# A change to a kernel

A Trainium2 kernel in Tile. Each change is traced through the code before it is run; then its result is given, and at the end why.

## The inputs

From the reference program:

~~~python
D_MODEL = 1024
BATCH = 1
SEQ = 1024
DEPTH = 2
N_A = DEPTH // 2
N_B = DEPTH - N_A
HEAD_DIM = 64
MIX_WIDTH = D_MODEL
MEM_LEN = 256
MEM_HEADS = 4
MEM_WIDTH = MEM_HEADS * HEAD_DIM
MAIN_WIDTH = MIX_WIDTH - MEM_WIDTH
POOL_WINDOWS = (2, 4, 8, 16)
POOL_GROUPS = len(POOL_WINDOWS)
POOL_GROUP_DIM = MAIN_WIDTH // POOL_GROUPS
SWA_Q_HEADS = MAIN_WIDTH // HEAD_DIM
SWA_KV_HEADS = 4
SWA_GROUP = SWA_Q_HEADS // SWA_KV_HEADS
KV_WIDTH = 2 * SWA_KV_HEADS * HEAD_DIM
MEM_KV_WIDTH = 2 * MEM_WIDTH
WINDOW = 128
BLOCK = 128
D_FF = 4 * D_MODEL
EPS = 1e-6
kernel_name = "yoco_pool_swa_sink_hybrid"
_drawn_inputs = setup_inputs
def setup_inputs(seed: int = 0) -> dict:
    key = jax.random.key(seed)
    ks = jax.random.split(key, 20)
    f32 = jnp.float32
    def nrm(k, shape, scale):
        return jax.random.normal(k, shape, f32) * scale
    def gain(k, shape):
        return 1.0 + 0.02 * jax.random.normal(k, shape, f32)
    return {
        "x": nrm(ks[0], (BATCH, SEQ, D_MODEL), 1.0),
        "mem": nrm(ks[1], (BATCH, MEM_LEN, D_MODEL), 1.0),
        "norm_mix": gain(ks[2], (DEPTH, D_MODEL)),
        "w_in": nrm(ks[3], (DEPTH, D_MODEL, MIX_WIDTH), D_MODEL ** -0.5),
        "pool_w": nrm(ks[4], (N_A, POOL_GROUPS, POOL_GROUP_DIM, POOL_GROUP_DIM), POOL_GROUP_DIM ** -0.5),
        "pool_scale": gain(ks[5], (N_A, MAIN_WIDTH)),
        "kv_norm": gain(ks[6], (D_MODEL,)),
        "w_kv": nrm(ks[7], (D_MODEL, KV_WIDTH), D_MODEL ** -0.5),
        "k_norm": gain(ks[8], (HEAD_DIM,)),
        "q_norm": gain(ks[9], (N_B, HEAD_DIM)),
        "sinks": nrm(ks[10], (N_B, SWA_Q_HEADS), 0.5),
        "mem_norm": gain(ks[11], (DEPTH, D_MODEL)),
        "w_mem_kv": nrm(ks[12], (DEPTH, D_MODEL, MEM_KV_WIDTH), D_MODEL ** -0.5),
        "mem_q_norm": gain(ks[13], (DEPTH, HEAD_DIM)),
        "mem_k_norm": gain(ks[14], (DEPTH, HEAD_DIM)),
        "w_out": nrm(ks[15], (DEPTH, MIX_WIDTH, D_MODEL), MIX_WIDTH ** -0.5),
        "norm_mlp": gain(ks[16], (DEPTH, D_MODEL)),
        "w_up": nrm(ks[17], (DEPTH, D_MODEL, D_FF), D_MODEL ** -0.5),
        "w_down": nrm(ks[18], (DEPTH, D_FF, D_MODEL), D_FF ** -0.5),
    }
def setup_inputs(seed=0):
    import zlib
    import numpy as np
    out = dict(_drawn_inputs(seed))
    spreads = {}
    factors = {'norm_mix': 3.985,
     'pool_scale': 4.198,
     'kv_norm': 8.0,
     'k_norm': 8.0,
     'q_norm': 8.0,
     'sinks': 200.0,
     'mem_norm': 8.0,
     'mem_q_norm': 8.0,
     'mem_k_norm': 8.0,
     'norm_mlp': 2.696}
    for name, (base, spread) in spreads.items():
        noise = np.random.default_rng([zlib.crc32(name.encode()), seed]).standard_normal(out[name].shape)
        drawn = base * np.exp(spread * noise) if base else spread * noise
        out[name] = __import__('jax').numpy.asarray(drawn.astype(out[name].dtype))
    for name, factor in factors.items():
        out[name] = (out[name] * factor).astype(out[name].dtype)
    return out
~~~

## The kernel

This version passes the check below. Parts that the changes do not touch are left out, as marked.

~~~python
from contextlib import ExitStack
import concourse.bass as bass
import concourse.tile as tile
from concourse import mybir
from concourse.masks import make_identity
from concourse._compat import with_exitstack
F32 = mybir.dt.float32
F32R = mybir.dt.float32r
AF = mybir.ActivationFunctionType
ALU = mybir.AluOpType
AX = mybir.AxisListType
PSUM = bass.MemoryType.PSUM
DRAM = bass.MemoryType.DRAM
P = 128
D = 1024
S = 1024
HALF = 512
NK = D // P
NT = S // P
DFF = 4096
FB = 512
NFB = DFF // FB
MEMLEN = 256
NH = 12
EPS = 1e-6
FAR = 3.0e38
@with_exitstack
def kernel_body(
    ctx: ExitStack,
# ... lines 30 to 50 left out
):
    nc = tc.nc
    x2, mem2, out2 = x[0], mem[0], out[0]
    def pool(name, bufs, **kw):
        return ctx.enter_context(tc.tile_pool(name=name, bufs=bufs, **kw))
    cst = pool("cst", 1)
    hp = pool("hp", 8)
    xp = pool("xp", 16)
    gp = pool("gp", 10)
    wp = pool("wp", 4)
    rawp = pool("rawp", 2)
    hrp = pool("hrp", 2)
    sp = pool("sp", 2)
    ysp = pool("ysp", 2)
    ptp = pool("ptp", 4)
    tp = pool("tp", 4)
    rbp = pool("rbp", 2)
    mkp = pool("mkp", 1)
    sm = pool("sm", 2)
    dr = pool("dr", 1, space=DRAM)
    mmps = pool("mmps", 3, space=PSUM)
    trps = pool("trps", 2, space=PSUM)
    sps = pool("sps", 2, space=PSUM)
    pvps = pool("pvps", 1, space=PSUM)
    def h_tile(shape=None, dtype=F32):
        return hp.tile(shape or [P, S], dtype, tag="h", name="h")
    def g_tile(shape=None, dtype=F32):
        return gp.tile(shape or [P, S], dtype, tag="g", name="g")
    def x_tile(shape=None, dtype=F32R):
        return xp.tile(shape or [P, 2, HALF], dtype, tag="x", name="x")
    def t_tile(shape=None):
        return tp.tile(shape or [P, HALF], F32, tag="t", name="t")
    def y_tile(shape=None):
        return ysp.tile(shape or [P, HALF], F32, tag="ys", name="ys")
    def s_tile():
        return sp.tile([P, 6, 256], F32, tag="s", name="s")
    def mm_tile():
        return mmps.tile([P, HALF], F32, tag="mm", name="mm")
    def tr_tile():
        return trps.tile([P, HALF], F32, tag="tr", name="tr")
    def small(n, tag):
        return sm.tile([P, n], F32, tag=tag, name=tag)
    ident = cst.tile([P, P], F32, name="ident")
    make_identity(nc, ident)
    ones = cst.tile([P, 1], F32, name="ones")
    nc.gpsimd.memset(ones, 1.0)
    ones_row = cst.tile([1, P], F32, name="ones_row")
    nc.gpsimd.memset(ones_row, 1.0)
    blk2 = cst.tile([P, 2], F32, name="blk2")
    nc.gpsimd.memset(blk2, 0.0)
    nc.gpsimd.memset(blk2[0:64, 0:1], 1.0)
    nc.gpsimd.memset(blk2[64:P, 1:2], 1.0)
    mhalf = cst.tile([P, 16], F32, name="mhalf")
    nc.gpsimd.memset(mhalf, -0.5)
    invcnt = cst.tile([P, 4, 16], F32, name="invcnt")
    for wi in range(4):
        w = 2 << wi
        for t in range(w):
            nc.gpsimd.memset(invcnt[:, wi, t:(t + 1) if t < w - 1 else 16], 1.0 / (t + 1))
    dist = cst.tile([P, 256], F32, name="dist")
    nc.gpsimd.iota(dist, pattern=[[-1, 256]], base=P, channel_multiplier=1,
                   allow_small_or_imprecise_dtypes=True)
    for sgn in range(2):
        nc.gpsimd.affine_select(out=dist, in_=dist, compare_op=ALU.is_ge, fill=FAR,
                                base=P if sgn == 0 else -1, pattern=[[-1 if sgn == 0 else 1, 256]],
                                channel_multiplier=1 if sgn == 0 else -1)
    vec_rows = t_tile()[0:68, 0:P]
    for r0, ap in ((0, norm_mix), (16, norm_mlp), (40, mem_norm)):
        nc.scalar.dma_start(out=vec_rows[r0:r0 + 16, :], in_=ap.rearrange("l (k p) -> (l k) p", p=P))
    nc.scalar.dma_start(out=vec_rows[32:40, :], in_=kv_norm.rearrange("(k p) -> k p", p=P))
    nc.scalar.dma_start(out=vec_rows[56:62, :], in_=pool_scale.rearrange("l (k p) -> (l k) p", p=P))
    for half in range(2):
        cs = slice(64 * half, 64 * half + 64)
        nc.scalar.dma_start(out=vec_rows[62:63, cs], in_=k_norm.rearrange("(a d) -> a d", a=1))
        nc.scalar.dma_start(out=vec_rows[63:64, cs], in_=q_norm)
        nc.scalar.dma_start(out=vec_rows[64:66, cs], in_=mem_q_norm)
        nc.scalar.dma_start(out=vec_rows[66:68, cs], in_=mem_k_norm)
    sink_row = cst.tile([1, NH], F32, name="sink_row")
    nc.scalar.dma_start(out=sink_row, in_=sinks)
    active, waiting = [], []
    def spawn(gen, delay=0.0):
        active.append([delay, gen])
    def step(task):
        try:
            task[0] = next(task[1])
            return True
        except StopIteration:
            return False
    def tick(us):
        for task in list(active):
            task[0] -= us
            if task[0] <= 0 and not step(task):
                active.remove(task)
        while waiting and len(active_tiles()) < 2:
            task = [0.0, waiting.pop(0), True]
            active.append(task)
            if not step(task):
                active.remove(task)
            break
    def launch(tiles, delay):
        def run():
            waiting.extend(tiles)
            return
            yield
        spawn(run(), delay)
    def active_tiles():
        return [t for t in active if len(t) == 3]
    def drain(tiles_too=True):
        while active or (tiles_too and waiting):
            tick(0.65)
    def split(src, dst, gain=None):
        hi, lo = dst[:, 0], dst[:, 1]
        if gain is None:
            nc.scalar.activation(hi, src, AF.Copy)
            nc.vector.tensor_tensor(lo, src, hi.bitcast(F32), op=ALU.subtract)
        else:
            nc.scalar.activation(hi, src, AF.Copy, scale=gain)
            nc.vector.scalar_tensor_tensor(lo, src, gain, hi.bitcast(F32), op0=ALU.mult, op1=ALU.subtract)
    def fetch_unit(srcs, nk):
        raw = rawp.tile([P, nk, P], F32, tag="raw", name="raw")
        for cs, ap in srcs:
            nc.sync.dma_start(out=raw[:, :, cs], in_=ap.rearrange("(k p) n -> p k n", p=P))
        return raw
    def load_unit(srcs, nk, gain=None):
        return split_unit(fetch_unit(srcs, nk), nk, gain)
    def split_unit(raw, nk, gain=None):
        parts = []
        for k0 in range(0, nk, 4):
            n = min(4, nk - k0)
            r = raw[:, k0:k0 + n, :]
            if gain is not None:
                nc.gpsimd.tensor_tensor(
                    r, r, gain[:, k0:k0 + n].rearrange("p (k o) -> p k o", o=1).broadcast_to([P, n, P]), op=ALU.mult)
            w = wp.tile([P, 2, 4, P], F32R, tag="w", name="w")
            split(r, w[:, :, 0:n, :])
            parts.append(w)
        return lambda k, s: parts[k // 4][:, s, k % 4, :]
    ALL = slice(0, P)
    def mm3(ps, wsel, asel, ks, us=0.65):
        n = len(ks)
        for i, k in enumerate(ks):
            w0, w1 = wsel(k, 0), wsel(k, 1)
            a0, a1 = asel(k, 0), asel(k, 1)
            nc.tensor.matmul(ps, w0, a0, start=i == 0, stop=False)
            nc.tensor.matmul(ps, w0, a1, start=False, stop=False)
            nc.tensor.matmul(ps, w1, a0, start=False, stop=i == n - 1)
            tick(us)
    def transpose4(dst_ps, srcs):
        for i, s in enumerate(srcs):
            nc.tensor.transpose(dst_ps[:, i * P:(i + 1) * P], s, ident)
    def rows_of(col, j0):
        ps = tr_tile()
        transpose4(ps, [col[:, j0 + j:j0 + j + 1].broadcast_to([P, P]) for j in range(4)])
        return ps
    class Norm:
        def __init__(self, rows=True):
            self.rows = rows
            self.acc = [None, None]
            self.col = sm.tile([P, NT], F32, tag="rstd", name="rstd")
            self.r2 = sm.tile([P, NT], F32, tag="rstd2", name="rstd2")
            self.rowb = [None, None]
        def add(self, hf, src):
            if self.acc[hf] is None:
                self.acc[hf] = t_tile()
                nc.scalar.activation(self.acc[hf], src, AF.Square)
            else:
                sq = t_tile()
                nc.scalar.activation(sq, src, AF.Square)
                nc.gpsimd.tensor_tensor(self.acc[hf], self.acc[hf], sq, op=ALU.add)
        def finish(self, hf):
            def run():
                yield 2.5
                ps = tr_tile()
                for j in range(4):
                    nc.tensor.matmul(ps[:, j:j + 1], self.acc[hf][:, j * P:(j + 1) * P], ones, start=True, stop=True)
                yield from self.from_sum(hf, ps[:, 0:4])
            spawn(run())
        def from_sum(self, hf, ss):
            v = small(4, "v4")
            nc.vector.tensor_scalar(v, ss, 1.0 / D, EPS, op0=ALU.mult, op1=ALU.add)
            c = self.col[:, 4 * hf:4 * hf + 4]
            nc.gpsimd.tensor_tensor(c, v, mhalf[:, 0:4], op=ALU.pow)
            r2 = self.r2[:, 4 * hf:4 * hf + 4]
            nc.vector.scalar_tensor_tensor(r2, c, 1.0 / 64, c, op0=ALU.mult, op1=ALU.mult)
            if self.rows:
                yield 2.0
                ps = rows_of(self.col, 4 * hf)
                self.rowb[hf] = rbp.tile([P, HALF], F32, tag="rb", name="rb")
                nc.scalar.activation(self.rowb[hf], ps, AF.Copy)
    def hs(hf):
        return slice(hf * HALF, (hf + 1) * HALF)
    hd = [dr.tile([P, S], F32, name=f"hd{n}") for n in range(NK)]
    h = [None] * NK
    xs = [[None] * NK, [None] * NK]
    def xsel(hf):
        return lambda k, s: xs[hf][k][:, s]
    def load_x(nrm, between):
# ... lines 248 to 257 left out
        for hf in range(2):
            tk = toks[4 * hf:4 * hf + 4]
            for n in range(NK):
                ps = mm_tile() if n % 2 else sps.tile([P, HALF], F32, tag="sps", name="sps")
# ... lines 262 to 273 left out
        def finish():
            for hf in range(2):
                for j in range(4):
                    t = 4 * hf + j
                    nc.scalar.activation(toks[t], toks[t], AF.Square, accum_out=xsum[:, t:t + 1])
                    yield 1.2
                yield from nrm.from_sum(hf, xsum[:, 4 * hf:4 * hf + 4])
        return finish
    memT = []
    def load_mem():
# ... lines 284 to 293 left out
        nc.vector.tensor_scalar(mv_, msum, 1.0 / D, EPS, op0=ALU.mult, op1=ALU.add)
        mrs = small(2, "mrs")
        nc.gpsimd.tensor_tensor(mrs, mv_, mhalf[:, 0:2], op=ALU.pow)
        for j in range(2):
            nc.vector.tensor_scalar(mtok[j], mtok[j], mrs[:, j:j + 1], None, op0=ALU.mult)
        memT.extend(g_tile([P, 4, MEMLEN]) for _ in range(2))
        for kk in range(4):
            ps = tr_tile()
            transpose4(ps, [mtok[j][:, (2 * kk + i) * P:(2 * kk + i + 1) * P] for i in range(2) for j in range(2)])
            nc.vector.tensor_copy(memT[kk // 2][:, 2 * (kk % 2):2 * (kk % 2) + 2, :],
                                  ps.rearrange("p (a m) -> p a m", a=2))
    memkv_d = dr.tile([P, 1024], F32, name="memkv_d")
    def mem_layer(l, alloc):
        kv = g_tile() if l == 1 else mkp.tile([P, 1024], F32, tag="mk", name="mk")
        ms = []
        for kk in range(4):
            m = alloc([P, 2, 2, MEMLEN], F32R)
            for i in range(2):
                k = 2 * kk + i
                split(memT[k // 4][:, k % 4, :], m[:, :, i, :], g_mem[l][:, k:k + 1])
            ms.append(m)
        def asel(k, s):
            return ms[k // 2][:, s, k % 2, :]
        def k_tail(u, y):
            sq = t_tile([P, MEMLEN])
            nc.gpsimd.tensor_tensor(sq, y, y, op=ALU.mult)
            yield 1.0
            st = tr_tile()
            for j in range(2):
                nc.tensor.matmul(st[:, 2 * j:2 * j + 2], sq[:, j * P:(j + 1) * P], blk2, start=True, stop=True)
            v = small(4, "v4")
            nc.vector.tensor_scalar(v, st[:, 0:4], 1.0 / 64, EPS, op0=ALU.mult, op1=ALU.add)
            r = small(4, "r4")
            nc.gpsimd.tensor_tensor(r, v, mhalf[:, 0:4], op=ALU.pow)
            rb = t_tile([P, 4, 64])
            nc.vector.tensor_copy(rb, r.rearrange("p (a o) -> p a o", o=1).broadcast_to([P, 4, 64]))
            yield 2.0
            bp = tr_tile()
            for j in range(2):
                nc.tensor.transpose(bp[:, j * P:(j + 1) * P],
                                    rb[:, 2 * j:2 * j + 2, :].rearrange("p a o -> p (a o)"), ident)
            nc.vector.scalar_tensor_tensor(kv[:, u * MEMLEN:(u + 1) * MEMLEN], y, kg[:, 1 + l:2 + l],
                                           bp[:, 0:MEMLEN], op0=ALU.mult, op1=ALU.mult)
        def v_tail(u, y):
            yield 0.7
            bp = tr_tile()
            for j in range(2):
                nc.tensor.transpose(bp[:, j * P:(j + 1) * P], y[:, j * P:(j + 1) * P], ident)
            dst = kv[:, 512:1024].rearrange("p (j f) -> p j f", j=2)[:, :, (u - 2) * P:(u - 1) * P]
            nc.vector.tensor_copy(dst, bp[:, 0:MEMLEN].rearrange("p (j f) -> p j f", j=2))
        for u in range(4):
            wsel = load_unit([(ALL, w_mem_kv[l][:, u * P:(u + 1) * P])], NK)
            ps = mm_tile()[:, 0:MEMLEN]
            mm3(ps, wsel, asel, range(NK), 0.33)
            y = y_tile([P, MEMLEN])
            nc.scalar.activation(y, ps, AF.Copy)
            task = [0.0, (k_tail if u < 2 else v_tail)(u, y)]
            step(task)
            active.append(task)
        return kv
    def mem_queries(l, u, nrm, rm, q, raw=None, late=0.0):
        if raw is None:
            raw = fetch_unit([(ALL, w_in[l][:, 768 + u * P:768 + (u + 1) * P])], NK)
        wsel = split_unit(raw, NK, g_mix[l])
        for hf in range(2):
            ps = mm_tile()
            mm3(ps, wsel, xsel(hf), range(NK))
            nc.scalar.activation(q[:, hs(hf)], ps, AF.Copy)
            spawn(head_stats(q[:, hs(hf)], hf, nrm, rm[:, 4 * hf:4 * hf + 4, 2 * u:2 * u + 2]), late)
    def begin(gen):
        task = [0.0, gen]
        if step(task):
            active.append(task)
    def head_stats(y, hf, nrm, dst):
# ... lines 368 to 370 left out
        st = tr_tile()
# ... lines 372 to 374 left out
        v = sm.tile([P, 4, 2], F32, tag="hv", name="hv")
        r2b = nrm.r2[:, 4 * hf:4 * hf + 4].rearrange("p (j a) -> p j a", a=1).broadcast_to([P, 4, 2])
        rb = nrm.col[:, 4 * hf:4 * hf + 4].rearrange("p (j a) -> p j a", a=1).broadcast_to([P, 4, 2])
        nc.vector.tensor_tensor(v, sv, r2b, op=ALU.mult)
        nc.vector.tensor_scalar(v, v, EPS, None, op0=ALU.add)
        pw = sm.tile([P, 4, 2], F32, tag="hpw", name="hpw")
        nc.gpsimd.tensor_tensor(pw, v, mhalf[:, 0:8].rearrange("p (j a) -> p j a", a=2), op=ALU.pow)
        nc.vector.tensor_tensor(dst, pw, rb, op=ALU.mult)
    def pt_from(i, ps):
        pt = ptp.tile([P, 3 * P], F32, tag="pt", name="pt")
        if i % 2:
            nc.scalar.activation(pt[:, 0:ps.shape[1]], ps, AF.Copy)
        else:
            nc.vector.tensor_copy(pt[:, 0:ps.shape[1]], ps)
        return pt
    def mem_attn(n, kv, mq, rm, od):
        ts = slice(n * P, (n + 1) * P)
        sums = small(4, "msums")
        s = s_tile()
        for e in range(2):
            ln = slice(64 * e, 64 * e + 64)
            s_ps = sps.tile([P, 2, 256], F32, tag="sps", name="sps")
            for j in range(2):
                nc.tensor.matmul(s_ps[:, j, :], mq[j][ln, ts], kv[ln, j * MEMLEN:(j + 1) * MEMLEN],
                                 start=True, stop=True)
            m = small(2, "mm2")
            nc.vector.tensor_reduce(m, s_ps, axis=AX.X, op=ALU.max)
            nm = small(2, "nm2")
            nc.vector.scalar_tensor_tensor(nm, m, -1.0, rm[:, n, e::2], op0=ALU.mult, op1=ALU.mult)
            for j in range(2):
                nc.scalar.activation(s[:, 2 * e + j, :], s_ps[:, j, :], AF.Exp, bias=nm[:, j:j + 1],
                                     scale=rm[:, n, 2 * j + e:2 * j + e + 1],
                                     accum_out=sums[:, 2 * e + j:2 * e + j + 1])
        rinv = small(4, "mrinv")
        nc.vector.reciprocal(rinv, sums)
        for i in range(4):
            nc.gpsimd.tensor_scalar(s[:, i, :], s[:, i, :], rinv[:, i:i + 1], 1.0, op0=ALU.mult, op1=ALU.mult)
        yield 5.0
        pts = {}
        for e in range(2):
            ps = tr_tile()
            transpose4(ps, [s[:, 2 * e + j, b * P:(b + 1) * P] for j in range(2) for b in range(2)])
            for j in range(2):
                pts[e, j] = pt_from(j, ps[:, 2 * j * P:2 * (j + 1) * P])
        yield 1.3
        pv = pvps.tile([P, 3, P], F32, tag="pv", name="pv")
        for j in range(2):
            for b in range(2):
                for e in range(2):
                    c0 = 512 + b * 256 + (2 * j + e) * 64
                    nc.tensor.matmul(pv[64 * e:64 * e + 64, j, :], kv[:, c0:c0 + 64],
                                     pts[e, j][:, b * P:(b + 1) * P], start=b == 0, stop=b == 1)
        o = hrp.tile([P, HALF], F32, tag="hr", name="hr")[:, 0:3 * P].rearrange("p (a t) -> p a t", t=P)
        nc.scalar.activation(o[:, 0:2, :], pv[:, 0:2, :], AF.Copy)
        hf, c = n // 4, slice((n % 4) * P, (n % 4 + 1) * P)
        nc.sync.dma_start(out=od[hf][:, 0:2, c], in_=o[:, 0:2, :])
    def remix(od, i, hf, alloc=t_tile):
        t = alloc([P, HALF])
        nc.sync.dma_start(out=t, in_=od[hf][:, i, :])
        m = x_tile()
        split(t, m)
        return m
    def mlp(l, nrm, evac_last):
        def up(b, u, hid):
            wsel = load_unit([(ALL, w_up[l][:, b * FB + u * P:b * FB + (u + 1) * P])], NK)
            for hf in range(2):
                ps = mm_tile()
                mm3(ps, wsel, xsel(hf), range(NK))
                r = t_tile()
                nc.vector.scalar_tensor_tensor(r, ps, 0.0, nrm.rowb[hf], op0=ALU.max, op1=ALU.mult)
                nc.scalar.activation(r, r, AF.Square)
                g = g_tile([P, 2, HALF], F32R)
                split(r, g)
                hid[hf][u] = g
        def down(b, hid):
            for n2 in range(NK // 2):
                raw = rawp.tile([P, 4, 2 * P], F32, tag="raw", name="raw")
                nc.sync.dma_start(out=raw, in_=w_down[l][b * FB:(b + 1) * FB, n2 * 256:(n2 + 1) * 256]
                                  .rearrange("(k p) n -> p k n", p=P))
                for i in range(2):
# ... lines 455 to 472 left out
    def reload(n, hf):
        t = hrp.tile([P, HALF], F32, tag="hr", name="hr")
        nc.sync.dma_start(out=t, in_=hd[n][:, hs(hf)])
        return t
    def after_mix(n, hf, nrm, gain):
        src = h[n][:, hs(hf)]
        xs[hf][n] = x_tile()
        split(src, xs[hf][n], gain[:, n:n + 1])
        nrm.add(hf, src)
        if n == NK - 1:
            nrm.finish(hf)
# ... lines 484 to 488 left out
    cols = cst.tile([P, 68], F32, name="cols")
# ... lines 490 to 495 left out
    kg = cst.tile([P, 3], F32, name="kg")
    nc.vector.scalar_tensor_tensor(kg[:, 0:1], cols[:, 62:63], 0.125, cols[:, 63:64], op0=ALU.mult, op1=ALU.mult)
    nc.vector.scalar_tensor_tensor(kg[:, 1:3], cols[:, 64:66], 0.125, cols[:, 66:68], op0=ALU.mult, op1=ALU.mult)
    sps_ = tr_tile()
    nc.tensor.matmul(sps_[:, 0:NH], ones_row, sink_row, start=True, stop=True)
    sink_b = cst.tile([P, NH], F32, name="sink_b")
    nc.vector.tensor_copy(sink_b, sps_[:, 0:NH])
    load_mem()
    spawn(finish_x(), 4.0)
    rm = sm.tile([P, NT, 4], F32, tag="rm", name="rm")
    mq = [h_tile() for _ in range(2)]
    for u in range(2):
        mem_queries(0, u, nrm, rm, mq[u], first[0] if u == 0 else None, 14.0)
    mem1 = mem_layer(1, g_tile)
    memkv = mem_layer(0, g_tile)
    drain(False)
    nc.scalar.dma_start(out=memkv_d, in_=mem1)
    od_m = [dr.tile([P, 2, HALF], F32, name=f"od_m{hf}") for hf in range(2)]
    waiting.extend(mem_attn(n, memkv, mq, rm, od_m) for n in range(NT))
    mix = [[None] * NK, [None] * NK]
    PARTS = [[(0, P, 0)], [(0, 64, 0), (64, P, 1)], [(0, P, 1)], [(0, P, 2)], [(0, 64, 2), (64, P, 3)], [(0, P, 3)]]
    d_t = [[None] * 6, [None] * 6]
    def main_unit0(c):
        u = h_tile()
        parts = PARTS[c]
        levels = [g_tile() if c > 2 else h_tile() for _ in range(parts[-1][2] + 1)]
        wsel = load_unit([(ALL, w_in[0][:, c * P:(c + 1) * P])], NK, g_mix[0])
        for hf in range(2):
            ps = mm_tile()
            mm3(ps, wsel, xsel(hf), range(NK))
            nc.vector.tensor_tensor(u[:, hs(hf)], ps, nrm.rowb[hf], op=ALU.mult)
            pool_diff(c, hf, u, levels)
# ... lines 528 to 556 left out
    BLK = {(0, 0): 0, (0, 1): 1, (1, 0): 2, (1, 1): 3, (1, 2): 4, (2, 1): 5, (2, 2): 6}
    def pool_mix_weights(pr):
        raw = h_tile([P, 7, P])
        nc.gpsimd.memset(raw, 0.0)
        wa, wb = pool_w[0, 2 * pr], pool_w[0, 2 * pr + 1]
        for dst, src in (
            (raw[:, 0, :], wa[0:128, 0:128]),
            (raw[:, 1, 0:64], wa[0:128, 128:192]),
            (raw[0:64, 2, :], wa[128:192, 0:128]),
            (raw[0:64, 3, 0:64], wa[128:192, 128:192]),
            (raw[64:P, 3, 64:P], wb[0:64, 0:64]),
# ... lines 568 to 572 left out
        return raw
    def pool_mix(pr, wsel):
        for oc in (2, 1, 0):
            ics = [i for i in (2, 1, 0) if (i, oc) in BLK]
            c = 3 * pr + oc
            for hf in range(2):
                ps = mm_tile()
                mm3(ps, lambda i, s: wsel(BLK[(i, oc)], s), lambda i, s: d_t[hf][3 * pr + i][:, s], ics)
                m = x_tile()
                split(ps, m, g_pool[:, c:c + 1])
                mix[hf][c] = m
# ... lines 584 to 590 left out
        for hf in range(2):
# ... lines 592 to 599 left out
        for hf in range(2):
# ... lines 601 to 607 left out
    def last0(n, hf):
        src = h[n][:, hs(hf)]
        xs_next[hf][n] = x_tile()
        split(src, xs_next[hf][n])
        nrm1.add(hf, src)
        if n == NK - 1:
            nrm1.finish(hf)
        if hf == 1:
            nc.scalar.dma_start(out=hd[n], in_=h[n])
    mlp(0, nrm, last0)
    for hf in range(2):
        xs[hf][:] = xs_next[hf]
    nrm = nrm1
    memkv = mkp.tile([P, 1024], F32, tag="mk", name="mk")
    nc.sync.dma_start(out=memkv, in_=memkv_d)
    rm = sm.tile([P, NT, 4], F32, tag="rm", name="rm")
    mq = [h_tile() for _ in range(2)]
    for u in range(2):
        mem_queries(1, u, nrm, rm, mq[u])
    od_m = [dr.tile([P, 2, HALF], F32, name=f"od_n{hf}") for hf in range(2)]
    launch([mem_attn(n, memkv, mq, rm, od_m) for n in range(NT)], 5.0)
    bias = []
    def build_bias(after):
        for b3 in range(3):
            t = g_tile([P, 4, 256])
            for i in range(4):
                head = 4 * b3 + i
                slope = 2.0 ** (-8.0 * (head + 1) / NH)
                ins = nc.gpsimd.tensor_scalar(t[:, i, :], dist, -slope, 1.0, op0=ALU.mult, op1=ALU.mult)
                tc.add_manual_dep(
                    ins.ins, after.ins.name,
                    mybir.DependencyInfo(mybir.DependencyClass.Sync, mybir.DependencyReason.DATA),
                    reason="late")
            bias.extend(t[:, i, :] for i in range(4))
    def head_unit(weights, gain, kgain, dst):
        wsel = load_unit(weights, NK, gain)
        last = []
        def tail(hf, ps):
            y = y_tile()
            last.append(nc.scalar.activation(y, ps, AF.Copy))
            r = sm.tile([P, 4, 2], F32, tag="hr8", name="hr8")
            yield from head_stats(y, hf, nrm, r)
            rb = t_tile([P, 8, 64])
            nc.vector.tensor_copy(rb, r.rearrange("p j (a o) -> p (j a) o", o=1).broadcast_to([P, 8, 64]))
            yield 2.6
            bp = tr_tile()
            transpose4(bp, [rb[:, 2 * j:2 * j + 2, :].rearrange("p a o -> p (a o)") for j in range(4)])
            if kgain is None:
                nc.vector.tensor_tensor(dst[:, hs(hf)], y, bp, op=ALU.mult)
            else:
                nc.vector.scalar_tensor_tensor(dst[:, hs(hf)], y, kgain, bp, op0=ALU.mult, op1=ALU.mult)
        for hf in range(2):
            ps = mm_tile()
            mm3(ps, wsel, xsel(hf), range(NK))
            begin(tail(hf, ps))
        return last[-1]
    def v_unit(pr, dst):
        wsel = load_unit([(ALL, w_kv[:, 256 + pr * P:256 + (pr + 1) * P])], NK, g_kv)
        dv = dst.rearrange("p (t f) -> p t f", f=P)
        def tail(hf, ps):
            y = y_tile()
            nc.scalar.activation(y, ps, AF.Copy)
            yield 1.3
            bp = tr_tile()
            transpose4(bp, [y[:, j * P:(j + 1) * P] for j in range(4)])
            nc.vector.tensor_tensor(
                dv[:, 4 * hf:4 * hf + 4, :], bp.rearrange("p (j f) -> p j f", f=P),
                nrm.col[:, 4 * hf:4 * hf + 4].rearrange("p (j o) -> p j o", o=1).broadcast_to([P, 4, P]),
                op=ALU.mult)
        for hf in range(2):
            ps = mm_tile()
            mm3(ps, wsel, xsel(hf), range(NK))
            begin(tail(hf, ps))
    kh, vh, qh = [None] * 2, [None] * 2, [None] * 6
    def k_unit(pr, alloc):
        kh[pr] = alloc()
        return head_unit([(ALL, w_kv[:, pr * P:(pr + 1) * P])], g_kv, kg[:, 0:1], kh[pr])
    def q_unit(ci, alloc):
        pr, i = divmod(ci, 3)
        qh[ci] = alloc()
        ha, hb = 6 * pr + i, 6 * pr + 3 + i
        head_unit([(slice(0, 64), w_in[1][:, ha * 64:ha * 64 + 64]),
                   (slice(64, P), w_in[1][:, hb * 64:hb * 64 + 64])], g_mix[1], None, qh[ci])
    def vv_unit(pr, alloc):
        vh[pr] = alloc()
        v_unit(pr, vh[pr])
    def swa(n, pr, put):
        ts = slice(n * P, (n + 1) * P)
        nb = 1 if n == 0 else 2
        ko = (2 - nb) * P
        nms, sums = small(6, "snm"), small(6, "ssum")
        s = s_tile()
        for pair in ((0, 1), (3, 4), (2, 5)):
            s_ps = None
            for i, t in enumerate(pair):
                hd_ = 6 * pr + t
                e = t // 3
                ln = slice(64 * e, 64 * e + 64)
                if s_ps is None or pair == (2, 5):
                    s_ps = sps.tile([P, 2, 256], F32, tag="sps", name="sps")
                nc.tensor.matmul(s_ps[:, i, ko:], qh[3 * pr + t % 3][ln, ts],
                                 kh[pr][ln, (n - nb + 1) * P:(n + 1) * P], start=True, stop=True)
                mx = small(1, "smx")
                nc.vector.tensor_tensor_reduce(s[:, t, ko:], s_ps[:, i, ko:], bias[hd_][:, ko:], 1.0,
                                               sink_b[:, hd_:hd_ + 1], ALU.add, ALU.max, mx)
                nc.vector.tensor_scalar(nms[:, t:t + 1], mx, -1.0, None, op0=ALU.mult)
            for i, t in enumerate(pair):
                nc.scalar.activation(s[:, t, ko:], s[:, t, ko:], AF.Exp, bias=nms[:, t:t + 1],
                                     accum_out=sums[:, t:t + 1])
            if pair == (3, 4):
                yield 1.9
        es = small(6, "ses")
        nc.vector.tensor_tensor(es, nms, sink_b[:, 6 * pr:6 * pr + 6], op=ALU.add)
        nc.scalar.activation(es, es, AF.Exp)
        nc.vector.tensor_tensor(es, es, sums, op=ALU.add)
        rinv = small(6, "srinv")
        nc.vector.reciprocal(rinv, es)
        for t in range(6):
            nc.vector.tensor_scalar(s[:, t, ko:], s[:, t, ko:], rinv[:, t:t + 1], None, op0=ALU.mult)
        yield 5.0
        pts = {}
        for e in range(2):
            for b in range(nb):
                ps = tr_tile()
                transpose4(ps, [s[:, 3 * e + i, ko + b * P:ko + (b + 1) * P] for i in range(3)])
                pts[e, b] = pt_from(b if nb > 1 else e, ps[:, 0:3 * P])
            yield 1.3
        pv = pvps.tile([P, 3, P], F32, tag="pv", name="pv")
        pvf = pv.rearrange("p a t -> p (a t)")
        for b in range(nb):
            for e in range(2):
                c0 = (n - nb + 1 + b) * P + 64 * e
                nc.tensor.matmul(pvf[64 * e:64 * e + 64, :], vh[pr][:, c0:c0 + 64], pts[e, b][:, 0:3 * P],
                                 start=b == 0, stop=b == nb - 1)
        put(n, pv)
    gate = k_unit(0, h_tile)
    build_bias(gate)
    vv_unit(0, h_tile)
    for ci in range(3):
        q_unit(ci, h_tile)
    od_s = [dr.tile([P, 3, HALF], F32, name=f"od_s{hf}") for hf in range(2)]
    def put_lo(n, pv):
        o = hrp.tile([P, HALF], F32, tag="hr", name="hr")[:, 0:3 * P].rearrange("p (a t) -> p a t", t=P)
        nc.scalar.activation(o, pv, AF.Copy)
        hf, c = n // 4, slice((n % 4) * P, (n % 4 + 1) * P)
        nc.sync.dma_start(out=od_s[hf][:, :, c], in_=o)
    launch([swa(n, 0, put_lo) for n in range(NT)], 4.0)
    k_unit(1, h_tile)
    vv_unit(1, g_tile)
    for ci in range(3, 6):
        q_unit(ci, g_tile)
    drain()
    mix = [[None] * NK, [None] * NK]
    for hf in range(2):
        for j in range(2):
            mix[hf][6 + j] = remix(od_m, j, hf)
        for j in range(3):
            mix[hf][j] = remix(od_s, j, hf)
    for hf in range(2):
        for j in range(3):
            mix[hf][3 + j] = x_tile()
    def put_hi(n, pv):
        hf, c = n // 4, slice((n % 4) * P, (n % 4 + 1) * P)
        for j in range(3):
            split(pv[:, j, :], mix[hf][3 + j][:, :, c])
    def out_rows(pr, n):
        return [(slice(64 * e, 64 * e + 64),
                 w_out[1][384 * pr + 192 * e:384 * pr + 192 * e + 192, n * P:(n + 1) * P]
                 .rearrange("(i l) n -> l i n", l=64)) for e in range(2)]
    waiting.extend(swa(n, 1, put_hi) for n in range(NT))
    for n in range(NK):
        raw = rawp.tile([P, 5, P], F32, tag="raw", name="raw")
        for ln, ap in out_rows(0, n):
# ... lines 781 to 784 left out
        for hf in range(2):
# ... lines 786 to 791 left out
    for n in range(NK):
        raw = rawp.tile([P, 3, P], F32, tag="raw", name="raw")
        for ln, ap in out_rows(1, n):
            nc.sync.dma_start(out=raw[ln], in_=ap)
        wsel = split_unit(raw, 3)
        for hf in range(2):
# ... lines 798 to 801 left out
    def last1(n, hf):
        def run():
            yield 1.3
            ps = tr_tile()
            transpose4(ps, [h[n][:, hf * HALF + j * P:hf * HALF + (j + 1) * P] for j in range(4)])
            o = t_tile()
            nc.scalar.activation(o, ps, AF.Copy)
            nc.sync.dma_start(out=out2[hf * HALF:(hf + 1) * HALF, n * P:(n + 1) * P].rearrange("(j p) f -> p j f", p=P),
                              in_=o.rearrange("p (j f) -> p j f", f=P))
        spawn(run())
    mlp(1, nrm, last1)
    drain()
_INS = ["x", "mem", "norm_mix", "w_in", "pool_w", "pool_scale", "kv_norm", "w_kv", "k_norm", "q_norm", "sinks",
        "mem_norm", "w_mem_kv", "mem_q_norm", "mem_k_norm", "w_out", "norm_mlp", "w_up", "w_down"]
def kernel(**inputs):
# ... lines 817 to 821 left out
    for name in _INS:
        a = np.ascontiguousarray(np.asarray(inputs[name]))
        arrays[f"in_{name}"] = a
        args.append(nc.dram_tensor(f"in_{name}", a.shape, mybir.dt.from_np(a.dtype), kind="ExternalInput").ap())
    o = nc.dram_tensor("out_0", (1, S, D), F32, kind="ExternalOutput").ap()
# ... lines 827 to 831 left out
~~~

## The check

Each version is built for the chip and then run in the instruction-level simulator with its race detector on. The run must end, and the outputs must be finite and agree with the reference within bounds. A version can fail by a data race, a semaphore race, a deadlock, NaN or inf, wrong values, a read of memory that it has not written, or a refusal by the build. The simulator fills memory that was never written with NaN and refuses most reads of bytes that still belong to an earlier tile. Tile gives a tile its slot at its first write; tiles of one tag take their slots in the order in which the code first writes them, while other ready work may be reordered; a deadlock over slots is found when the kernel is built.

## Change 1, to the kernel above

~~~diff
--- before.py
+++ after.py
@@ -23,6 +23,7 @@
 MEMLEN = 256
 NH = 12
 EPS = 1e-6
+GB = 9
 FAR = 3.0e38
 @with_exitstack
 def kernel_body(
@@ -56,14 +57,15 @@
     cst = pool("cst", 1)
     hp = pool("hp", 8)
     xp = pool("xp", 16)
-    gp = pool("gp", 10)
+    gp = pool("gp", GB)
     wp = pool("wp", 4)
     rawp = pool("rawp", 2)
-    hrp = pool("hrp", 2)
-    sp = pool("sp", 2)
+    hrp = pool("hrp", 1)
+    qsp = pool("qsp", 4)
+    sp = pool("sp", 4)
     ysp = pool("ysp", 2)
     ptp = pool("ptp", 4)
-    tp = pool("tp", 4)
+    tp = pool("tp", 3)
     rbp = pool("rbp", 2)
     mkp = pool("mkp", 1)
     sm = pool("sm", 2)
@@ -82,8 +84,8 @@
         return tp.tile(shape or [P, HALF], F32, tag="t", name="t")
     def y_tile(shape=None):
         return ysp.tile(shape or [P, HALF], F32, tag="ys", name="ys")
-    def s_tile():
-        return sp.tile([P, 6, 256], F32, tag="s", name="s")
+    def s_tile(shape):
+        return sp.tile(shape, F32, tag="s", name="s")
     def mm_tile():
         return mmps.tile([P, HALF], F32, tag="mm", name="mm")
     def tr_tile():
@@ -107,13 +109,16 @@
         w = 2 << wi
         for t in range(w):
             nc.gpsimd.memset(invcnt[:, wi, t:(t + 1) if t < w - 1 else 16], 1.0 / (t + 1))
-    dist = cst.tile([P, 256], F32, name="dist")
-    nc.gpsimd.iota(dist, pattern=[[-1, 256]], base=P, channel_multiplier=1,
-                   allow_small_or_imprecise_dtypes=True)
-    for sgn in range(2):
-        nc.gpsimd.affine_select(out=dist, in_=dist, compare_op=ALU.is_ge, fill=FAR,
-                                base=P if sgn == 0 else -1, pattern=[[-1 if sgn == 0 else 1, 256]],
-                                channel_multiplier=1 if sgn == 0 else -1)
+    dist = cst.tile([P, P], F32, name="dist")
+    nc.gpsimd.iota(dist, pattern=[[-1, P]], base=0, channel_multiplier=1, allow_small_or_imprecise_dtypes=True)
+    below = t_tile([P, P])
+    nc.gpsimd.memset(below, 0.0)
+    nc.gpsimd.affine_select(out=below, in_=below, compare_op=ALU.is_ge, fill=float(P), base=0,
+                            pattern=[[-1, P]], channel_multiplier=1)
+    nc.vector.tensor_tensor(dist, dist, below, op=ALU.add)
+    causal = cst.tile([P, 2, P], mybir.dt.uint8, name="causal")
+    nc.vector.tensor_scalar(causal, below.rearrange("p (a k) -> p a k", a=1).broadcast_to([P, 2, P]), 0.0, None,
+                            op0=ALU.is_equal)
     vec_rows = t_tile()[0:68, 0:P]
     for r0, ap in ((0, norm_mix), (16, norm_mlp), (40, mem_norm)):
         nc.scalar.dma_start(out=vec_rows[r0:r0 + 16, :], in_=ap.rearrange("l (k p) -> (l k) p", p=P))
@@ -304,7 +309,9 @@
                                   ps.rearrange("p (a m) -> p a m", a=2))
     memkv_d = dr.tile([P, 1024], F32, name="memkv_d")
     def mem_layer(l, alloc):
-        kv = g_tile() if l == 1 else mkp.tile([P, 1024], F32, tag="mk", name="mk")
+        kt = g_tile()
+        kv = kt[:, 0:512]
+        vt = g_tile()[:, 0:512] if l == 1 else mkp.tile([P, 512], F32, tag="mkv", name="mkv")
         ms = []
         for kk in range(4):
             m = alloc([P, 2, 2, MEMLEN], F32R)
@@ -339,7 +346,7 @@
             bp = tr_tile()
             for j in range(2):
                 nc.tensor.transpose(bp[:, j * P:(j + 1) * P], y[:, j * P:(j + 1) * P], ident)
-            dst = kv[:, 512:1024].rearrange("p (j f) -> p j f", j=2)[:, :, (u - 2) * P:(u - 1) * P]
+            dst = vt.rearrange("p (j f) -> p j f", j=2)[:, :, (u - 2) * P:(u - 1) * P]
             nc.vector.tensor_copy(dst, bp[:, 0:MEMLEN].rearrange("p (j f) -> p j f", j=2))
         for u in range(4):
             wsel = load_unit([(ALL, w_mem_kv[l][:, u * P:(u + 1) * P])], NK)
@@ -350,7 +357,40 @@
             task = [0.0, (k_tail if u < 2 else v_tail)(u, y)]
             step(task)
             active.append(task)
-        return kv
+        return kv, vt
+    def stack_keys(src, hi, lo):
+        for e in range(2):
+            ln = slice(64 * e, 64 * e + 64)
+            ot = slice(64 - 64 * e, P - 64 * e)
+            nc.scalar.activation(hi[e][ln], src[ln], AF.Copy)
+            nc.vector.tensor_copy(hi[e][ot], src[ln])
+            nc.vector.tensor_tensor(lo[ln], src[ln], hi[e][ln].bitcast(F32), op=ALU.subtract)
+    def mem_keys(kv):
+        hi = mkp.tile([P, 4, MEMLEN], F32R, tag="mkh", name="mkh")
+        lo = mkp.tile([P, 2, MEMLEN], F32R, tag="mkl", name="mkl")
+        for j in range(2):
+            stack_keys(kv[:, j * MEMLEN:(j + 1) * MEMLEN], [hi[:, 2 * j + e, :] for e in range(2)], lo[:, j, :])
+        return hi, lo
+    stacks = {}
+    def query_stack(key, chunks, n):
+        if n % 2 == 0:
+            c = slice(n * P, n * P + 2 * P)
+            out_ = []
+            for q in chunks:
+                st = qsp.tile([P, 2, 2 * P], F32R, tag="qs", name="qs")
+                for e in range(2):
+                    ln = slice(64 * e, 64 * e + 64)
+                    ot = slice(64 - 64 * e, P - 64 * e)
+                    nc.scalar.activation(st[ln, e, :], q[ln, c], AF.Copy)
+                    nc.vector.tensor_tensor(st[ot, e, :], q[ln, c], st[ln, e, :].bitcast(F32), op=ALU.subtract)
+                out_.append(st)
+            stacks[key, n // 2] = out_
+        return stacks[key, n // 2]
+    def scores(ps, st, e, n, khi, klo):
+        ln = slice(64 * e, 64 * e + 64)
+        t = slice((n % 2) * P, (n % 2 + 1) * P)
+        nc.tensor.matmul(ps, st[:, e, t], khi, start=True, stop=False)
+        nc.tensor.matmul(ps, st[ln, e, t], klo[ln], start=False, stop=True)
     def mem_queries(l, u, nrm, rm, q, raw=None, late=0.0):
         if raw is None:
             raw = fetch_unit([(ALL, w_in[l][:, 768 + u * P:768 + (u + 1) * P])], NK)
@@ -387,33 +427,38 @@
         else:
             nc.vector.tensor_copy(pt[:, 0:ps.shape[1]], ps)
         return pt
-    def mem_attn(n, kv, mq, rm, od):
-        ts = slice(n * P, (n + 1) * P)
+    def mem_attn(key, n, mk, vt, mq, rm, od):
+        if n % 2 == 0:
+            query_stack(key, mq, n)
+            yield 1.3
+        qs = query_stack(key, mq, n)
+        khi, klo = mk
         sums = small(4, "msums")
-        s = s_tile()
+        rinv = small(4, "mrinv")
+        ss = []
         for e in range(2):
-            ln = slice(64 * e, 64 * e + 64)
+            s = s_tile([P, 2, MEMLEN])
+            ss.append(s)
             s_ps = sps.tile([P, 2, 256], F32, tag="sps", name="sps")
             for j in range(2):
-                nc.tensor.matmul(s_ps[:, j, :], mq[j][ln, ts], kv[ln, j * MEMLEN:(j + 1) * MEMLEN],
-                                 start=True, stop=True)
+                scores(s_ps[:, j, :], qs[j], e, n, khi[:, 2 * j + e, :], klo[:, j, :])
             m = small(2, "mm2")
             nc.vector.tensor_reduce(m, s_ps, axis=AX.X, op=ALU.max)
             nm = small(2, "nm2")
             nc.vector.scalar_tensor_tensor(nm, m, -1.0, rm[:, n, e::2], op0=ALU.mult, op1=ALU.mult)
             for j in range(2):
-                nc.scalar.activation(s[:, 2 * e + j, :], s_ps[:, j, :], AF.Exp, bias=nm[:, j:j + 1],
+                nc.scalar.activation(s[:, j, :], s_ps[:, j, :], AF.Exp, bias=nm[:, j:j + 1],
                                      scale=rm[:, n, 2 * j + e:2 * j + e + 1],
                                      accum_out=sums[:, 2 * e + j:2 * e + j + 1])
-        rinv = small(4, "mrinv")
-        nc.vector.reciprocal(rinv, sums)
-        for i in range(4):
-            nc.gpsimd.tensor_scalar(s[:, i, :], s[:, i, :], rinv[:, i:i + 1], 1.0, op0=ALU.mult, op1=ALU.mult)
+            nc.vector.reciprocal(rinv[:, 2 * e:2 * e + 2], sums[:, 2 * e:2 * e + 2])
+            for j in range(2):
+                i = 2 * e + j
+                nc.gpsimd.tensor_scalar(s[:, j, :], s[:, j, :], rinv[:, i:i + 1], 1.0, op0=ALU.mult, op1=ALU.mult)
         yield 5.0
         pts = {}
         for e in range(2):
             ps = tr_tile()
-            transpose4(ps, [s[:, 2 * e + j, b * P:(b + 1) * P] for j in range(2) for b in range(2)])
+            transpose4(ps, [ss[e][:, j, b * P:(b + 1) * P] for j in range(2) for b in range(2)])
             for j in range(2):
                 pts[e, j] = pt_from(j, ps[:, 2 * j * P:2 * (j + 1) * P])
         yield 1.3
@@ -421,8 +466,8 @@
         for j in range(2):
             for b in range(2):
                 for e in range(2):
-                    c0 = 512 + b * 256 + (2 * j + e) * 64
-                    nc.tensor.matmul(pv[64 * e:64 * e + 64, j, :], kv[:, c0:c0 + 64],
+                    c0 = b * 256 + (2 * j + e) * 64
+                    nc.tensor.matmul(pv[64 * e:64 * e + 64, j, :], vt[:, c0:c0 + 64],
                                      pts[e, j][:, b * P:(b + 1) * P], start=b == 0, stop=b == 1)
         o = hrp.tile([P, HALF], F32, tag="hr", name="hr")[:, 0:3 * P].rearrange("p (a t) -> p a t", t=P)
         nc.scalar.activation(o[:, 0:2, :], pv[:, 0:2, :], AF.Copy)
@@ -440,7 +485,7 @@
             for hf in range(2):
                 ps = mm_tile()
                 mm3(ps, wsel, xsel(hf), range(NK))
-                r = t_tile()
+                r = y_tile()
                 nc.vector.scalar_tensor_tensor(r, ps, 0.0, nrm.rowb[hf], op0=ALU.max, op1=ALU.mult)
                 nc.scalar.activation(r, r, AF.Square)
                 g = g_tile([P, 2, HALF], F32R)
@@ -507,11 +552,13 @@
     for u in range(2):
         mem_queries(0, u, nrm, rm, mq[u], first[0] if u == 0 else None, 14.0)
     mem1 = mem_layer(1, g_tile)
-    memkv = mem_layer(0, g_tile)
+    memkv, memv = mem_layer(0, g_tile)
     drain(False)
-    nc.scalar.dma_start(out=memkv_d, in_=mem1)
+    for i in range(2):
+        nc.scalar.dma_start(out=memkv_d[:, i * 512:(i + 1) * 512], in_=mem1[i])
+    memk = mem_keys(memkv)
     od_m = [dr.tile([P, 2, HALF], F32, name=f"od_m{hf}") for hf in range(2)]
-    waiting.extend(mem_attn(n, memkv, mq, rm, od_m) for n in range(NT))
+    launch([mem_attn(0, n, memk, memv, mq, rm, od_m) for n in range(NT)], 0.0)
     mix = [[None] * NK, [None] * NK]
     PARTS = [[(0, P, 0)], [(0, 64, 0), (64, P, 1)], [(0, P, 1)], [(0, P, 2)], [(0, 64, 2), (64, P, 3)], [(0, P, 3)]]
     d_t = [[None] * 6, [None] * 6]
@@ -618,27 +665,29 @@
     for hf in range(2):
         xs[hf][:] = xs_next[hf]
     nrm = nrm1
-    memkv = mkp.tile([P, 1024], F32, tag="mk", name="mk")
-    nc.sync.dma_start(out=memkv, in_=memkv_d)
+    memkv = t_tile()
+    nc.sync.dma_start(out=memkv, in_=memkv_d[:, 0:512])
+    memv = mkp.tile([P, 512], F32, tag="mkv", name="mkv")
+    nc.sync.dma_start(out=memv, in_=memkv_d[:, 512:1024])
+    memk = mem_keys(memkv)
     rm = sm.tile([P, NT, 4], F32, tag="rm", name="rm")
     mq = [h_tile() for _ in range(2)]
     for u in range(2):
         mem_queries(1, u, nrm, rm, mq[u])
     od_m = [dr.tile([P, 2, HALF], F32, name=f"od_n{hf}") for hf in range(2)]
-    launch([mem_attn(n, memkv, mq, rm, od_m) for n in range(NT)], 5.0)
+    launch([mem_attn(1, n, memk, memv, mq, rm, od_m) for n in range(NT)], 5.0)
     bias = []
     def build_bias(after):
-        for b3 in range(3):
-            t = g_tile([P, 4, 256])
-            for i in range(4):
-                head = 4 * b3 + i
+        for heads in (range(0, 8), range(8, NH)):
+            t = g_tile([P, len(heads), P])
+            for i, head in enumerate(heads):
                 slope = 2.0 ** (-8.0 * (head + 1) / NH)
                 ins = nc.gpsimd.tensor_scalar(t[:, i, :], dist, -slope, 1.0, op0=ALU.mult, op1=ALU.mult)
                 tc.add_manual_dep(
                     ins.ins, after.ins.name,
                     mybir.DependencyInfo(mybir.DependencyClass.Sync, mybir.DependencyReason.DATA),
                     reason="late")
-            bias.extend(t[:, i, :] for i in range(4))
+                bias.append(t[:, i, :])
     def head_unit(weights, gain, kgain, dst):
         wsel = load_unit(weights, NK, gain)
         last = []
@@ -655,7 +704,8 @@
             if kgain is None:
                 nc.vector.tensor_tensor(dst[:, hs(hf)], y, bp, op=ALU.mult)
             else:
-                nc.vector.scalar_tensor_tensor(dst[:, hs(hf)], y, kgain, bp, op0=ALU.mult, op1=ALU.mult)
+                nc.vector.scalar_tensor_tensor(y, y, kgain, bp, op0=ALU.mult, op1=ALU.mult)
+                stack_keys(y, [dst[e][:, hs(hf)] for e in range(2)], dst[2][:, hs(hf)])
         for hf in range(2):
             ps = mm_tile()
             mm3(ps, wsel, xsel(hf), range(NK))
@@ -680,7 +730,7 @@
             begin(tail(hf, ps))
     kh, vh, qh = [None] * 2, [None] * 2, [None] * 6
     def k_unit(pr, alloc):
-        kh[pr] = alloc()
+        kh[pr] = [alloc([P, S], F32R) for _ in range(3)]
         return head_unit([(ALL, w_kv[:, pr * P:(pr + 1) * P])], g_kv, kg[:, 0:1], kh[pr])
     def q_unit(ci, alloc):
         pr, i = divmod(ci, 3)
@@ -692,29 +742,37 @@
         vh[pr] = alloc()
         v_unit(pr, vh[pr])
     def swa(n, pr, put):
-        ts = slice(n * P, (n + 1) * P)
+        chunks = qh[3 * pr:3 * pr + 3]
+        if n % 2 == 0:
+            query_stack(2 + pr, chunks, n)
+            yield 1.9
+        qs = query_stack(2 + pr, chunks, n)
         nb = 1 if n == 0 else 2
         ko = (2 - nb) * P
+        keys = slice((n - nb + 1) * P, (n + 1) * P)
         nms, sums = small(6, "snm"), small(6, "ssum")
-        s = s_tile()
-        for pair in ((0, 1), (3, 4), (2, 5)):
-            s_ps = None
-            for i, t in enumerate(pair):
+        s = s_tile([P, 6, P])
+        for group in ((0, 1), (3, 4), (2,), (5,)):
+            s_ps = sps.tile([P, 2, 256], F32, tag="sps", name="sps")
+            m = len(group)
+            e = group[0] // 3
+            sg = s[:, group[0]:group[0] + m, :]
+            for i, t in enumerate(group):
+                scores(s_ps[:, i, ko:], qs[t % 3], e, n, kh[pr][e][:, keys], kh[pr][2][:, keys])
+            if nb == 2:
+                nc.scalar.activation(sg, s_ps[:, 0:m, 0:P], AF.Copy)
+            else:
+                nc.gpsimd.memset(sg, -FAR)
+            nc.vector.copy_predicated(sg, causal[:, 0:m, :], s_ps[:, 0:m, P:2 * P])
+            for t in group:
                 hd_ = 6 * pr + t
-                e = t // 3
-                ln = slice(64 * e, 64 * e + 64)
-                if s_ps is None or pair == (2, 5):
-                    s_ps = sps.tile([P, 2, 256], F32, tag="sps", name="sps")
-                nc.tensor.matmul(s_ps[:, i, ko:], qh[3 * pr + t % 3][ln, ts],
-                                 kh[pr][ln, (n - nb + 1) * P:(n + 1) * P], start=True, stop=True)
                 mx = small(1, "smx")
-                nc.vector.tensor_tensor_reduce(s[:, t, ko:], s_ps[:, i, ko:], bias[hd_][:, ko:], 1.0,
+                nc.vector.tensor_tensor_reduce(s[:, t, :], s[:, t, :], bias[hd_], 1.0,
                                                sink_b[:, hd_:hd_ + 1], ALU.add, ALU.max, mx)
                 nc.vector.tensor_scalar(nms[:, t:t + 1], mx, -1.0, None, op0=ALU.mult)
-            for i, t in enumerate(pair):
-                nc.scalar.activation(s[:, t, ko:], s[:, t, ko:], AF.Exp, bias=nms[:, t:t + 1],
+                nc.scalar.activation(s[:, t, :], s[:, t, :], AF.Exp, bias=nms[:, t:t + 1],
                                      accum_out=sums[:, t:t + 1])
-            if pair == (3, 4):
+            if group == (3, 4):
                 yield 1.9
         es = small(6, "ses")
         nc.vector.tensor_tensor(es, nms, sink_b[:, 6 * pr:6 * pr + 6], op=ALU.add)
@@ -723,15 +781,23 @@
         rinv = small(6, "srinv")
         nc.vector.reciprocal(rinv, es)
         for t in range(6):
-            nc.vector.tensor_scalar(s[:, t, ko:], s[:, t, ko:], rinv[:, t:t + 1], None, op0=ALU.mult)
+            nc.vector.tensor_scalar(s[:, t, :], s[:, t, :], rinv[:, t:t + 1], None, op0=ALU.mult)
         yield 5.0
         pts = {}
         for e in range(2):
-            for b in range(nb):
-                ps = tr_tile()
-                transpose4(ps, [s[:, 3 * e + i, ko + b * P:ko + (b + 1) * P] for i in range(3)])
-                pts[e, b] = pt_from(b if nb > 1 else e, ps[:, 0:3 * P])
-            yield 1.3
+            ps = tr_tile()
+            transpose4(ps, [s[:, 3 * e + i, :] for i in range(3)])
+            pt = pt_from(1, ps[:, 0:3 * P])
+            pts[e, nb - 1] = pt
+            if nb == 2:
+                prev = ptp.tile([P, 3 * P], F32, tag="pt", name="pt")
+                pts[e, 0] = prev
+                for dst, base, sgn in ((prev, -1, 1), (pt, 0, -1)):
+                    nc.gpsimd.affine_select(
+                        out=dst.rearrange("p (i q) -> p i q", q=P), in_=pt.rearrange("p (i q) -> p i q", q=P),
+                        compare_op=ALU.is_ge, fill=0.0, base=base, pattern=[[0, 3], [-sgn, P]],
+                        channel_multiplier=sgn)
+        yield 3.2
         pv = pvps.tile([P, 3, P], F32, tag="pv", name="pv")
         pvf = pv.rearrange("p a t -> p (a t)")
         for b in range(nb):
@@ -744,7 +810,7 @@
     build_bias(gate)
     vv_unit(0, h_tile)
     for ci in range(3):
-        q_unit(ci, h_tile)
+        q_unit(ci, h_tile if ci < 2 else g_tile)
     od_s = [dr.tile([P, 3, HALF], F32, name=f"od_s{hf}") for hf in range(2)]
     def put_lo(n, pv):
         o = hrp.tile([P, HALF], F32, tag="hr", name="hr")[:, 0:3 * P].rearrange("p (a t) -> p a t", t=P)
@@ -752,10 +818,10 @@
         hf, c = n // 4, slice((n % 4) * P, (n % 4 + 1) * P)
         nc.sync.dma_start(out=od_s[hf][:, :, c], in_=o)
     launch([swa(n, 0, put_lo) for n in range(NT)], 4.0)
-    k_unit(1, h_tile)
     vv_unit(1, g_tile)
     for ci in range(3, 6):
         q_unit(ci, g_tile)
+    k_unit(1, h_tile)
     drain()
     mix = [[None] * NK, [None] * NK]
     for hf in range(2):
~~~

### Trace

1. The diff, in order.
   - `GB = 9`; `gp` goes from 10 to `GB`, `hrp` 2→1, `tp` 4→3, `sp` 2→4, and a new `qsp` has 4 buffers.
   - `s_tile(shape)` takes a shape.
   - `dist` becomes [P,P]; `below` is a t tile; `causal` is a uint8 [P,2,P] tile in `cst`.
   - `mem_layer` splits keys (`kt`, g) from values (`vt`, g or `mkv`).
   - New: `stack_keys`, `mem_keys` (tags `mkh`, `mkl`), `query_stack` (tag `qs`), `scores`.
   - `mem_attn` uses stacks and two s tiles.
   - `mlp.up` uses `y_tile` for `r`.
   - Layer 1 reloads keys into a t tile and values into `mkv`.
   - `build_bias` makes two g tiles.
   - `kh[pr]` is three F32R h tiles.
   - `swa` merges two key blocks into one 128-wide score block and splits it after the transpose.
   - `qh[2]` moves to g, and `k_unit(1)` moves last.

2. Mask and distance. `below` keeps 0 where p-k >= 0 and takes 128 elsewhere. `dist` = p-k, plus 128 where k > p. Row 0: k=0 gives 0, k=1 gives 127, k=127 gives 1. The old 256-wide form kept c <= p+128 and c >= p+1, so every k has exactly one valid block. `causal` is 1 where k <= p. The merge is right.

3. `swa` with n=0. Is a column read unwritten? nb=1 and ko=128. `scores` writes `s_ps[:, i, 128:]`, `memset(sg, -FAR)` fills s, and `copy_predicated` takes only `s_ps[:, 0:m, P:2 * P]`. All of it is written. -3e38 plus a bias of at most a hundred or so in size stays finite, and its exponential is 0. For n=1..7 the ACT copy of columns 0:128 fills `sg` first. The predicated copy has one PSUM data input, and its mask starts at partition 0 like its output. Closed.

4. The split after the transpose. Partition is key k, free is q. `prev`: -1+k-q >= 0 keeps k > q. `pt`: q-k >= 0 keeps k <= q. `prev` is made from the full `pt` before the in-place select. `pts[e, 0]` meets `vh` block n-1 and `pts[e, 1]` meets block n. For n=0, `pts[e, nb - 1]` is `pts[e, 0]`, which meets block 0. Right.

5. Scores. For e=0 the stack has q-hi in rows 0:64 and q-lo in 64:128, while key hi stands in both halves. The first matmul gives (qhi+qlo)·khi, and the second adds qhi·klo over `ln`. For e=1 the rows swap consistently. The two inputs of each subtract share the start partition `ln`, so the quadrant hang of the Trainium skill's VectorE page has no pair here. Each `s_ps` holds one e only; the groups (2,) and (5,) have separate tiles. The second group's `start=True` clears bits of a bank whose first group is already complete. Closed.

6. Memory values. `dst` puts unit u-2 at f = (u-2)*128 inside 256 per j, and the reader takes `c0 = b * 256 + (2 * j + e) * 64`. The highest is 256+192+64 = 512. In bounds. `mem1` is stored in halves at 0:512 and 512:1024 and reloaded the same way.

7. Stack slots: does `qs` with 4 buffers lock? `swa` n=0 writes 3 and yields. n=1 starts next tick and issues its scores; n=0 issues its own at 1.9 and 3.8. n=2 starts only once one of them has ended, about 10.7 on, when both have all scores issued. n=6 repeats that after n=4 and 5. `mem_attn` takes 2 per pair. No cycle.

8. The s and pt slots. Two active `mem_attn` tasks take 2+2 of 4 s tiles. A `swa` step writes its four pt tiles together, and its value matmuls need no further tr or pt tile, so a second task waits only for those. No cycle.

9. h slots. Layer 1: `mq` 2, `kh[0]` 3, `vh[0]` 1, `qh[0..1]` 2, eight in all. `kh[1]` needs 3: two come from `mq`, whose last reader is `query_stack` at n=6; the third comes after `swa(7, 0)`. Besides its two h slots, the waiting `stack_keys` holds only y tiles; `swa` takes neither. Ready work passes it. The out-projection evacuation is left out, so nothing is concluded about it.

10. g slots. Memory phase: memT 2, `mem1` 2, `kt` 1, four `ms`: 9, the pool's size, with layer 1's `ms` already released. Layer 1: bias 2, `qh[2]`, `vh[1]`, `qh[3..5]`: 7. The counts fit; the order in `mlp` is partly left out.

11. Space. qsp adds 8 KiB and mkp 4 KiB, while gp, hrp and tp give back 4+2+2. All pools are entered on one `ctx`, so they coexist. Bytes per partition: hp 8×4096 = 32768; xp 16×4096 = 65536; gp 9×4096 = 36864; wp 4×4096 = 16384; rawp 2×4096 = 8192; hrp 2048; qsp 4×2048 = 8192; sp 4×3072 = 12288; ysp 4096; ptp 4×1536 = 6144; tp 3×2048 = 6144; rbp 4096; mkp 2048+4096+2048 = 8192.
   Running sum: 32768, 98304, 135168, 151552, 159744, 161792, 169984, 182272, 186368, 192512, 198656, 202752, 210944.

12. The small pools. Printed `cst`: ident 512, ones_row 512, dist 512, causal 256, invcnt 256, cols 288 padded, mhalf 64, sink_row 64, sink_b 64, and 32 each for ones, blk2 and kg: 2624. `sm` has about twenty tags, two buffers each, at least 32 bytes and 128 for `rm`: about 1.5 KB. The total is about 215100.

13. The limit. The Trainium skill's SBUF page gives 224 KiB active, about 208 KiB after the DMA-descriptor scratch: about 212,800. Pools without `cst` and `sm` leave about 1,900 bytes, and the printed `cst` alone needs 2624. Does the same sum refute the passing kernel? There: 32768+65536+40960+16384+8192+4096+12288+4096+6144+8192+4096+4096 = 206848, plus `cst` 2880 and `sm` about 1.5 KB: about 211300, which fits with some 1.5 KB spare. The change grows by 4096-256 = 3840. It goes over by about 2 KB. The lines of `kernel` that build `nc` are left out; a smaller scratch set there would raise the limit.

14. Weighing. The arithmetic, masks, stacks and slot orders close. The one finding is space, met while building and on every schedule. The residual doubt is the unseen construction of `nc`. The forecast is that the build refuses the kernel for lack of SBUF.

Verdict before the run: the build refuses it (chance of passing: 36 in 100).

### Result

The version was refused by the build.

~~~text
ValueError: Not enough space for pool "mkp" with 8 kb per partition, max_allocated=0 in MemoryType.SB. There was 7.28125 kb per partition left
  Pool allocated at kernel.py:56
  line 894, in kernel: kernel_body(tc, *args, o)
~~~

## Trying a fix

Steps 11 to 13 found this: `mkp` needs the 8192 bytes counted there, and 7.28125 kb, 7456 bytes, remain; `sm` still follows with about 1.5 KB. A repair must free about 2.3 KB. Changing `sp` from 4 to 3 frees 3072 and keeps every stack.

~~~diff
--- before.py
+++ after.py
@@ -63,5 +63,5 @@
     hrp = pool("hrp", 1)
     qsp = pool("qsp", 4)
-    sp = pool("sp", 4)
+    sp = pool("sp", 3)
     ysp = pool("ysp", 2)
     ptp = pool("ptp", 4)
~~~

With 10528 bytes left before `mkp`, 2336 remain for `sm`, whose printed tags need 1344 and whose left-out ones likely add little. One `mem_attn` step writes both its s tiles, so two tasks reach a fourth tile only after one holds a complete pair; its transposes release that pair without waiting for the other task. `swa` takes one each. The remaining doubt is a hidden fault, chiefly three `kh[1]` tiles in h during the left-out output projection. Chance of passing: 66 in 100.

The patched version passed the check.

The run confirms that freeing 3072 bytes lets all pools fit and that three s tiles serve two tasks on the built schedule; it was not run on a chip. It does not show the size of `sm`. The patch cures the shortage and gives up one s buffer, so two `mem_attn` tasks can no longer both hold a pair. Lowering `wp` from 4 to 3 would free 4096 bytes, at the cost of a weight buffer.

## Why change 1 failed

All pools are entered on one `ctx`, so their bytes per partition add up: each tag takes its buffer count times its largest tile, within what the Trainium skill's SBUF page leaves after the DMA scratch. Before the change, two s tiles of 6144 bytes took the same 12288 as four of 3072, and `mkp` held a single 4096-byte tile, with no `qsp` beside it.

On a chip. The build refuses this version, so no program exists and nothing reaches a chip.

The trace in hindsight. The forecast was right: steps 11 to 13 decided it, and their sums recount. The estimated overshoot of about 2 KB agrees with 736 bytes plus roughly 1.5 KB for `sm`.

Step 9 is false in "the third comes after `swa(7, 0)`": `qh[0]` and `qh[1]` are read only in `query_stack`, last at n=6, so a slot frees in `swa(6, 0)`.

The doubt in step 13 about the unseen construction of `nc` is settled as to this pool: the build had too little. The size of `sm` was an estimate. The patched version, differing only in `sp`, shows that the masks, stacks and slot orders of the change meet the check, with three s slots instead of four.

To carry over. When a change adds a pool or a tag, enlarges a tile or changes buffer counts, add up every pool in bytes per partition, counts times the largest tile of each tag, and include the small pools: here `mkp` missed by 736 bytes.
